# A change to a kernel

A Trainium2 kernel in raw Bass. Each change is traced through the code before it is run; then its result is given, and at the end why.

## The inputs

From the reference program:

~~~python
D_MODEL = 1024
BATCH = 1
SEQ = 1024
DEPTH = 2
CTX_LEN = 256
GRID_W = 64
D_MIX = D_MODEL
N_GROUPS = 4
GROUP_W = D_MIX // N_GROUPS
HEAD_DIM = 64
GROUP_HEADS = GROUP_W // HEAD_DIM
NORM_EPS = 1e-6
CONV_W = GROUP_W
MLA_HEADS = GROUP_HEADS
MLA_NOPE = HEAD_DIM
MLA_ROPE = HEAD_DIM // 2
MLA_QK = MLA_NOPE + MLA_ROPE
MLA_V = HEAD_DIM
MLA_W = MLA_HEADS * MLA_V
KV_RANK = D_MODEL // 8
ROPE_BASE = 10000.0
Q_BLOCK = 128
RWKV_HEADS = GROUP_HEADS
RWKV_N = HEAD_DIM
RWKV_W = GROUP_W
DECAY_LORA = 64
ICLR_LORA = 64
GATE_LORA = 128
RWKV_GN_EPS = 64e-5
RET_HEADS = GROUP_HEADS
RET_DK = HEAD_DIM
RET_DV = HEAD_DIM
RET_W = GROUP_W
RET_CHUNK = 128
RET_THETA_BASE = 10000.0
N_EXP = 16
CAP_FACTOR = 2
EXP_FF = D_MODEL
COLS_CONV = 3 * CONV_W
COLS_MLA = MLA_HEADS * MLA_QK + KV_RANK + MLA_ROPE
COLS_RWKV = 3 * RWKV_W + DECAY_LORA + ICLR_LORA + GATE_LORA
COLS_RET = 4 * RET_W
IN_COLS = COLS_CONV + COLS_MLA + COLS_RWKV + COLS_RET
~~~

The reference program's inputs, by name, type and shape:

~~~text
x: float32 [1, 1024, 1024]
c: float32 [1, 1024]
ctx: float32 [1, 256, 1024]
c_ctx: float32 [1024]
w_ada: float32 [2, 1024, 6144]
b_ada: float32 [2, 6144]
g_norm1: float32 [2, 1024]
g_norm2: float32 [2, 1024]
w_in: float32 [2, 1024, 3360]
w_out: float32 [2, 1024, 1024]
conv_w: float32 [2, 3, 256]
g_out_conv: float32 [2, 256]
g_kv_norm: float32 [2, 128]
w_uk: float32 [2, 128, 256]
w_uv: float32 [2, 128, 256]
g_q_norm: float32 [2, 96]
g_k_norm: float32 [2, 96]
g_out_mla: float32 [2, 256]
rwkv_mu: float32 [2, 1024]
rwkv_w0: float32 [2, 2, 256]
rwkv_w2: float32 [2, 2, 64, 256]
rwkv_a0: float32 [2, 2, 256]
rwkv_a2: float32 [2, 2, 64, 256]
rwkv_g2: float32 [2, 128, 256]
rwkv_k_k: float32 [2, 256]
rwkv_k_a: float32 [2, 256]
rwkv_r_k: float32 [2, 256]
g_ln_x: float32 [2, 256]
g_ret_norm: float32 [2, 256]
w_router: float32 [2, 1024, 16]
b_router: float32 [2, 16]
w_gate: float32 [2, 16, 1024, 1024]
w_up: float32 [2, 16, 1024, 1024]
w_down: float32 [2, 16, 1024, 1024]
~~~

## The kernel

This version passes the check below. Parts that the changes do not touch are left out, as marked.

~~~python
from contextlib import ExitStack
import numpy as np
import concourse.bass as bass
from concourse import mybir
ALU = mybir.AluOpType
ACT = mybir.ActivationFunctionType
F32 = mybir.dt.float32
I32 = mybir.dt.int32
U32 = mybir.dt.uint32
AX_X = mybir.AxisListType.X
P = 128
D = 1024
KT = D // P
CTX, SEQ = 256, 1024
# ... lines 15 to 21 left out
HD = 64
H = 4
# ... lines 24 to 26 left out
NE, FF = 16, 1024
CAPX, CAPC = 2 * SEQ // NE, 2 * CTX // NE
# ... lines 29 to 40 left out
    def up(self, n=1):
        self.made += n
        return self.sem, n
    def at(self, k):
        return self.sem, self.base + k
# ... lines 46 to 64 left out
def linker(eng, sig):
    def link(ins):
        ins.then_inc(*sig.up())
        eng.wait_ge(sig.sem, sig.made)
    return link
# ... lines 70 to 74 left out
    after, from_ = i[:, None] % CH > j[None, :], i[:, None] % CH >= j[None, :]
# ... lines 76 to 93 left out
    sc = HD ** -0.5
# ... lines 95 to 108 left out
    tok = np.arange(SEQ, dtype=f)
# ... lines 110 to 141 left out
        self.nc, self.g, self.I, self.blocks, self.bank, self.ring = nc, g, I, blocks, bank, ring
# ... lines 143 to 145 left out
        self.rows = self.bias
        sg = g.sg
        self.w_in, self.b_in = [sg(f"mod_in{i}") for i in range(ring)], sg("mod_bias_in")
        self.summed, self.used, self.ready, self.stored = sg("mod_mm"), sg("mod_used"), sg("mod_ready"), sg("stored")
# ... lines 150 to 161 left out
    def product(self, pe, j):
        b, k = divmod(j, MOD_LOADS)
        pe.wait_ge(*self.w_in[j % self.ring].at(16 * (j // self.ring + 1)))
        if k == 0 and b:
            pe.wait_ge(*self.used.at(b))
        for q in range(4):
            ins = self.nc.tensor.matmul(self.g.ps[32 * q:32 * q + 32, self.bank, :], self.g.cond[:, k], self.w[:, j % self.ring, q],
                                        start=(k == 0), stop=(k == KT - 1))
        ins.then_inc(*self.summed.up())
# ... lines 171 to 183 left out
    sg, ps, hT = g.sg, g.ps, g.hT
    with ExitStack() as cx:
        sb = Bufs(nc, cx, f"n{l}")
# ... lines 187 to 194 left out
        first, NW, RW = l == 0, 4, 3
# ... lines 196 to 203 left out
        tr, ev_a, ev_d, coef, chain = sg("transposed"), sg("evac_a"), sg("evac_d"), sg("coef"), sg("dve_chain")
# ... lines 205 to 348 left out
def stage_project(nc, g, I, l, M, need_ctx):
    sg, ps, hT, yT = g.sg, g.ps, g.hT, g.yT
# ... lines 351 to 368 left out
    NB, RW, RO = 6, 3, 6
# ... lines 370 to 373 left out
        sb = Bufs(nc, cx, f"p{l}")
# ... lines 375 to 380 left out
        cw, go, gm = sb("cw", [P, 3, 2]), sb("go", [P, 2]), sb("gm", [P, 2])
        w_in = [sg(f"w_slot{i}") for i in range(RW)]
        st = [sg(f"out_slot{i}") for i in range(RO)]
        mm, ev, small, chain = sg("mm_done"), [sg("evac_a"), sg("evac_d")], sg("small_in"), sg("dve_chain")
# ... lines 385 to 572 left out
    sg, ps, hT = g.sg, g.ps, g.hT
# ... lines 574 to 578 left out
        sb = Bufs(nc, cx, f"m{l}")
# ... lines 580 to 595 left out
        small, tabs_in, chain = sg("small_in"), sg("mla_tabs"), sg("dve_chain")
# ... lines 597 to 819 left out
def stage_mla_attend(nc, g, I, l, S, need_ctx):
    sg, ps, yT = g.sg, g.ps, g.yT
# ... lines 822 to 840 left out
    with ExitStack() as cx:
        sb = Bufs(nc, cx, f"a{l}")
# ... lines 843 to 849 left out
        chain, pw_in = sg("dve_chain"), sg("rw_g")
        sc, mxd, ex, tg = sg("at_sc"), sg("at_mx"), sg("at_ex"), sg("at_st")
        te_a, te_d, pv, ote = sg("evac_a"), sg("evac_d"), sg("at_pv"), sg("at_ote")
        otr, od, ytr, ye = sg("at_otr"), sg("at_od"), sg("transposed"), sg("at_ye")
# ... lines 854 to 858 left out
        with nc.Block() as block:
# ... lines 860 to 928 left out
            def _(dve):
                link = linker(dve, chain)
                for s in range(NU + 8):
# ... lines 932 to 936 left out
                    if s < NU:
                        dve.wait_ge(*sc.at(s + 1))
                        b = SB[s % 2]
                        src = ps[:, b:b + 3, :].rearrange("p b n -> p (b n)")[:, 0:units[s][2] * P]
# ... lines 941 to 950 left out
            def _(act):
                for s in range(NU + 8):
# ... lines 953 to 962 left out
                    if s < NU:
                        act.wait_ge(*mxd.at(s + 1))
                        b = SB[s % 2]
                        src = ps[:, b:b + 3, :].rearrange("p b n -> p (b n)")[:, 0:units[s][2] * P]
# ... lines 967 to 985 left out
def stage_retention(nc, g, I, l, R_rwkv, need_ctx):
    sg, ps, yT = g.sg, g.ps, g.yT
    t_first = 0 if need_ctx else NCT
    with ExitStack() as cx:
        sb = Bufs(nc, cx, f"r{l}")
# ... lines 991 to 1003 left out
        dm = sb("dm", [P, H, P])
# ... lines 1005 to 1013 left out
        z_in, small, chain = [sg(f"w_slot{i}") for i in range(2)], sg("small_in"), sg("dve_chain")
# ... lines 1015 to 1149 left out
        sg.settle(stage_over=False)
        sc, ptd, om, sqd, od, ytr, ye, sbd = (sg(n) for n in ("at_sc", "at_ex", "at_pv", "at_ote", "normed", "transposed", "evac_a", "rt_sb"))
# ... lines 1152 to 1277 left out
def bank(ps, b, w):
    return ps[:, b:b + (w + 511) // 512, :].rearrange("p b n -> p (b n)")[:, 0:w]
def stage_rwkv_prep(nc, g, I, l, R, p):
    sg, ps, M = g.sg, g.ps, R["M"]
# ... lines 1282 to 1289 left out
    NB = 2 * NT
    DBANKS, RING = ((6, 7), (3, 4)), ((0, 1), (2, 5))
    bkd, dm, cd, rm, ru, rs = ([sg(f"rw_{n}{d}") for d in range(2)] for n in ("bkd", "dmm", "cmp", "spr", "rmul", "rsub"))
# ... lines 1293 to 1295 left out
    sqd, wm, am, ssm, acted, gxd, gd, exd, chain = (sg(n) for n in ("sq_done", "rw_wm", "rw_am", "rw_ssm", "evac_a", "rw_gx",
# ... lines 1297 to 1304 left out
    with nc.Block() as block:
# ... lines 1306 to 1318 left out
        def _(pe):
            def product(b, lhsT, rhs, spans):
                for s, (t0, tw) in enumerate(spans):
                    ins = nc.tensor.matmul(ps[:, b + s, 0:tw], lhsT, rhs[:, t0:t0 + tw], start=True, stop=True)
                return ins
# ... lines 1324 to 1478 left out
def stage_rwkv_scan(nc, g, I, l, R, p, need_ctx):
    sg, ps, M, yT = g.sg, g.ps, R["M"], g.yT
# ... lines 1481 to 1485 left out
    with ExitStack() as cx:
        sb = Bufs(nc, cx, f"s{l}{p}")
# ... lines 1488 to 1495 left out
        S = [sb(f"S{d}", [P, 3, CH]) for d in DD]
# ... lines 1497 to 1501 left out
        p1, um, nl, ts, tx = sig("p1"), sig("um"), sig("nl"), sig("ts"), sig("tx")
        xm, xe, tm, wm, we, mv, mve = sig("xm"), sig("xe"), sig("tm"), sig("wm"), sig("we"), sig("mv"), sig("mve")
        umm, ue, smm, su, ye = sig("umm"), sig("ue"), sig("smm"), sig("su"), sig("ye")
        chain = sg("dve_chain")
# ... lines 1506 to 1512 left out
        def rows(d, s, a):
            return BT[0 if a == 3 else d][:, order[d][s], a]
        with nc.Block() as block:
# ... lines 1516 to 1623 left out
            def _(dve):
# ... lines 1625 to 1652 left out
                def masked(d, s):
                    dve.wait_ge(*p1[d].at(s + 1))
                    nc.vector.tensor_tensor(UM[d][:, s % 2].rearrange("p h a n -> p h (a n)"), ps[:, LV[d]:LV[d] + 2, 0:4 * CH],
                                            R["masks"][:, d].rearrange("p a n -> p (a n)").unsqueeze(1).broadcast_to([P, 2, 4 * CH]),
                                            ALU.mult).then_inc(*um[d].up())
# ... lines 1658 to 1699 left out
            def _(pool):
                for s in range(NT):
# ... lines 1702 to 1710 left out
                    for v in range(NLV):
                        for d in DD:
                            pool.wait_ge(*um[d].at(s + 1))
# ... lines 1714 to 1718 left out
            def _(act):
# ... lines 1720 to 1725 left out
                def x_out(d, s, v):
                    act.wait_ge(*xm[d].at(s * NLV + v + 1))
                    nc.scalar.copy(X[d][:].rearrange("p u n -> p (u n)"), ps[:, LV[d], 0:P]).then_inc(*xe[d].up())
                def mv_out(d, s):
                    act.wait_ge(*mv[d].at(s + 1))
                    nc.scalar.copy(MV[d][:], ps[:, LV[d] + 1, 0:P]).then_inc(*mve[d].up())
# ... lines 1732 to 1743 left out
def load_w_out(sp, g, I, l, k, done):
    sp.dma_start(g.M[:, k, 0:D], I["w_out"][l, k * P:(k + 1) * P]).then_inc(*done.up(16))
def stage_rwkv_out(nc, g, I, l, R, need_ctx):
    sg, ps, M = g.sg, g.ps, R["M"]
# ... lines 1748 to 1752 left out
    with ExitStack() as cx:
        sb = Bufs(nc, cx, f"ro{l}")
        br = sb("br", [P, 2, P])
        eps = sb("eps", [P, 1])
        mm, ycd, sqd, brd, lnd, bond, chain = (sg(n) for n in ("mm_done", "normed", "sq_done", "coef", "ln_done", "rw_g", "dve_chain"))
        w_in = sg("small_in")
        with nc.Block() as block:
            @block.sync
            def _(sp):
                for k in W_EARLY:
                    load_w_out(sp, g, I, l, k, w_in)
                sp.wait_ge(*w_in.at(16 * len(W_EARLY)))
# ... lines 1765 to 1828 left out
def stage_out(nc, g, I, l, need_ctx):
    sg, ps, yT = g.sg, g.ps, g.yT
    tiles = list(range(0 if need_ctx else NCT, NT))
    with ExitStack() as cx:
        sb = Bufs(nc, cx, f"o{l}")
        rows = sb("rows", [P, 2, 3, D])
# ... lines 1835 to 1839 left out
        h2 = sb("h2", [P, 2, D])
        hT2 = sb("hT2", [P, KT, P])
# ... lines 1842 to 1850 left out
        w_in, small, x_in, chain = sg("w_slot2"), sg("small_in"), [sg(f"w_slot{i}") for i in range(2)], sg("dve_chain")
        om, xd, sqd, hd, tr, te = sg("mm_done"), sg("coef"), sg("sq_done"), sg("normed"), sg("transposed"), sg("evac_a")
        lm, lgd, exd, afd, at, ae = sg("ro_lm"), sg("ro_lg"), sg("ro_ex"), sg("ro_aff"), sg("ro_at"), sg("ro_ae")
        xs, hs = [sg(f"out_slot{i}") for i in range(2)], [sg(f"out_slot{2 + i}") for i in range(2)]
        with nc.Block() as block:
            @block.sync
            def _(sp):
                for k in W_LATE:
                    load_w_out(sp, g, I, l, k, w_in)
                for s in range(2):
                    for n, c in enumerate((2, 3, 4)):
                        sp.dma_start(rows[:, s, n], row(g.mod[l, s, c * D:(c + 1) * D])).then_inc(*small.up(16))
# ... lines 1863 to 1879 left out
            def _(pool):
                for n, t in enumerate(tiles):
                    ts = slice(n * P, (n + 1) * P)
                    pool.wait_ge(*xd.at(n + 1))
                    pool.dma_start(g.sum_rows(l)[ts], xo[:, n % 2]).then_inc(*xs[n % 2].up(16))
                    pool.wait_ge(*g.vr.at(n + 1))
                    nc.gpsimd.tensor_tensor(st[:, 1:2], st[:, 1:2], g.mhalf[:, 0:1], ALU.pow).then_inc(*g.rq.up())
                    pool.wait_ge(*hd.at(n + 1))
                    pool.dma_start(g.h2[ts], h2[:, n % 2]).then_inc(*hs[n % 2].up(16))
# ... lines 1889 to 1891 left out
            def _(pe):
                def proj(n, ks):
# ... lines 1894 to 1896 left out
                    for i in ks:
                        k = KO[i]
                        if n == 0 and k == W_LATE[0]:
                            pe.wait_ge(*w_in.at(16 * len(W_LATE)))
# ... lines 1901 to 1905 left out
                def turned(n):
                    pe.wait_ge(*hd.at(n + 1))
# ... lines 1908 to 1919 left out
                def by_expert(n):
                    pe.wait_ge(*afd.at(n + 1))
                    nc.tensor.transpose(ps[0:NE, 7, P:2 * P], ex[:], g.ident).then_inc(*at.up())
# ... lines 1923 to 1940 left out
            def _(dve):
# ... lines 1942 to 1945 left out
                def rows_out(n):
# ... lines 1947 to 1949 left out
                    if n >= 2:
                        dve.wait_ge(*xs[n % 2].at(16 * (n // 2)))
                    link(nc.vector.tensor_tensor(xo[:, n % 2], bank(ps, 2 * (n % 2), D), rows[:, s, 0], ALU.mult))
                    nc.vector.tensor_tensor(xo[:, n % 2], xo[:, n % 2], xi_[:, n % 2], ALU.add).then_inc(*xd.up())
                def second_norm(n):
                    s = 1 if tiles[n] < NCT else 0
                    dve.wait_ge(*sqd.at(n + 1))
                    nc.vector.tensor_scalar(st[:, 1:2], st[:, 0:1], 1.0 / D, EPS, ALU.mult, ALU.add).then_inc(*g.vr.up())
                    dve.wait_ge(*g.rq.at(n + 1))
                    if n >= 2:
                        dve.wait_ge(*hs[n % 2].at(16 * (n // 2)))
                    link(nc.vector.scalar_tensor_tensor(h2[:, n % 2], xo[:, n % 2], st[:, 1:2], rows[:, s, 2], ALU.mult, ALU.mult))
                    nc.vector.tensor_tensor(h2[:, n % 2], h2[:, n % 2], rows[:, s, 1], ALU.add).then_inc(*hd.up())
                def softmax(n):
# ... lines 1964 to 1966 left out
                    nc.vector.tensor_scalar(lg[:], lg[:], st[:, 2:3], None, ALU.subtract).then_inc(*lgd.up())
# ... lines 1968 to 1988 left out
            def _(act):
                N = len(tiles)
                for n in range(N + 1):
# ... lines 1992 to 1996 left out
                    if n >= 1:
                        act.wait_ge(*lgd.at(n))
                        nc.scalar.activation(ex[:], lg[:], ACT.Exp, accum_out=st[:, 3:4]).then_inc(*exd.up())
                    if n < N:
# ... lines 2001 to 2012 stand in the diff
    NP = 64 + NE if need_ctx else 32 + NE
    A, B, C = slice(0, NE), slice(32, 32 + NE), slice(64, 64 + NE)
    t0 = float(CTX if need_ctx else 0)
    with ExitStack() as cx:
        sb = Bufs(nc, cx, f"k{l}")
# ... lines 2018 to 2024 left out
        small, found, tr, te, fl, chain = sg("small_in"), sg("normed"), sg("transposed"), sg("evac_d"), sg("coef"), sg("dve_chain")
        with nc.Block() as block:
            @block.sync
            def _(sp):
                sp.dma_start(flip[:], g.C["flip"]).then_inc(*small.up(16))
                for j in range(MOE_RW):
                    load_expert_part(sp, g, I, l, j)
            @block.vector
            def _(dve):
                link = linker(dve, chain)
# ... lines 2035 to 2050 left out
                nc.vector.tensor_tensor(g.gate[:, 0], tt[:, 0, A], ps[:, 1, 0:NE], ALU.max)
                link(nc.vector.tensor_tensor(sel[:], tt[:, 0, A], ps[:, 1, 0:NE], ALU.is_ge))
                link(nc.vector.tensor_tensor(dif[:], tt[:, 1, A], ps[:, 1, NE:2 * NE], ALU.subtract))
                link(nc.vector.tensor_tensor(dif[:], dif[:], sel[:], ALU.mult))
                link(nc.vector.tensor_tensor(dif[:], dif[:], ps[:, 1, NE:2 * NE], ALU.add))
                nc.vector.tensor_copy(g.tok[:, 0], dif[:])
                if need_ctx:
                    nc.vector.tensor_copy(g.gate[0:CAPC, 1], tt[0:CAPC, 0, C])
                    nc.vector.tensor_copy(g.tok[0:CAPC, 1], tt[0:CAPC, 1, C])
                    for q in range(4):
                        nc.vector.tensor_scalar(g.tok4[32 * q:32 * q + 32], ps[32 * q:32 * q + 32, 2, 0:NE], 4.0, float(q), ALU.mult, ALU.add)
                    nc.vector.tensor_copy(g.gate4[:], ps[:, 2, NE:2 * NE])
            @block.tensor
            def _(pe):
                pe.wait_ge(*small.at(16))
                pe.wait_ge(*found.at(1))
                nc.tensor.transpose(ps[:, 0, 0:NP], val[:], g.ident[0:NP, 0:NP])
                nc.tensor.transpose(ps[:, 0, NP:2 * NP], idf[:], g.ident[0:NP, 0:NP]).then_inc(*tr.up())
                for q in range(4 if need_ctx else 0):
                    nc.tensor.matmul(ps[32 * q:32 * q + 32, 2, 0:NE], idf[C, 0:CAPC], g.ident[C, C], start=True, stop=True)
                    nc.tensor.matmul(ps[32 * q:32 * q + 32, 2, NE:2 * NE], val[C, 0:CAPC], g.ident[C, C], start=True, stop=True)
                pe.wait_ge(*te.at(1))
                for i in range(2):
                    ins = nc.tensor.matmul(ps[:, 1, i * NE:(i + 1) * NE], flip[:], tt[:, i, B], start=True, stop=True)
                ins.then_inc(*fl.up())
        sg.settle()
# ... lines 2077 to 2109 stand in the diff
                sp.dma_start(rows[:], row(g.mod[l, 0, 5 * D:6 * D])).then_inc(*small.up(16))
                if need_ctx:
                    for q in range(4):
# ... lines 2113 to 2305 stand in the diff
def build(nc, I, C, out, dbg=None):
    g = Core()
    g.nc = nc
    kind = "Internal"
    def dram(name, shape):
        if dbg is not None and name in dbg:
            return nc.dram_tensor("out_dbg_" + name, shape, F32, kind="ExternalOutput").ap()
        return nc.dram_tensor(name, shape, F32, kind=kind).ap()
    g.mod = dram("mod_rows", [DEPTH, 2, 6 * D])
    g.x = dram("x_rows", [T, D])
    g.h2 = dram("h2_rows", [T, D])
# ... lines 2317 to 2326 left out
    with ExitStack() as ctx:
        g.sg = Signals(ctx, nc)
        fixed = Bufs(nc, ctx, "all")
        g.ps = ctx.enter_context(nc.psum_tensor("ps", [P, 8, 512], F32))
        tabs = fixed("tabs", [P, 3, P])
        g.ident, g.ones, g.blk = tabs[:, 0], tabs[:, 1], tabs[:, 2]
        g.aff = fixed("aff", [64 + NE, SEQ // 2])
        g.tok = fixed("tok", [P, 2, NE], I32)
        g.gate = fixed("gate", [P, 2, NE])
        g.tok4 = fixed("tok4", [P, NE], I32)
        g.gate4 = fixed("gate4", [P, NE])
# ... lines 2338 to 2354 left out
        for l in range(DEPTH):
            need_ctx = l < DEPTH - 1
            with ExitStack() as lay:
                g.yT = lay.enter_context(nc.sbuf_tensor(f"yT{l}", [P, KT, T], F32))
                M = g.M = lay.enter_context(nc.sbuf_tensor(f"M{l}", [P, 8, T], F32))
                with ExitStack() as mix:
# ... lines 2361 to 2377 left out
                    for p in range(2):
                        with ExitStack() as pr:
# ... lines 2380 to 2386 left out
                                ob = Bufs(nc, one, f"ro{l}{p}")
                                R["dsel"] = ob("dsel", [P, DB + 2])
                                R.update((n, ob(n, [P, 2, T])) for n in ("SG", "GX"))
                                stage_rwkv_prep(nc, g, I, l, R, p)
# ... lines 2391 to 2397 stand in the diff
        'w_uk', 'w_uv', 'g_q_norm', 'g_k_norm', 'g_out_mla', 'rwkv_mu', 'rwkv_w0', 'rwkv_w2', 'rwkv_a0', 'rwkv_a2', 'rwkv_g2',
        'rwkv_k_k', 'rwkv_k_a', 'rwkv_r_k', 'g_ln_x', 'g_ret_norm', 'w_router', 'b_router', 'w_gate', 'w_up', 'w_down']
def kernel(**inputs):
    import numpy as _np
# ... lines 2402 to 2405 left out
    arrays, I, C = {}, {}, {}
# ... lines 2407 to 2409 left out
        I[name] = nc.dram_tensor(f"in_{name}_dram", a.shape, _mybir.dt.from_np(a.dtype), kind="ExternalInput").ap()
# ... lines 2411 to 2413 left out
    out = nc.dram_tensor("out_0_dram", (1, SEQ, D), F32, kind="ExternalOutput").ap()
# ... lines 2415 to 2417 left out
~~~

## The check

Each version is built for the chip and then run in the instruction-level simulator with its race detector on. The run must end, and the outputs must be finite and agree with the reference within bounds. A version can fail by a data race, a semaphore race, a deadlock, NaN or inf, wrong values, a read of memory that it has not written, or a refusal by the build. The simulator fills memory that was never written with NaN and refuses most reads of bytes that still belong to an earlier tile.

## Change 1, to the kernel above

~~~diff
--- before.py
+++ after.py
@@ -2001,12 +2001,16 @@
                         act.wait_ge(*tr.at(n + 1))
                         nc.scalar.copy(hT2[:].rearrange("p k n -> p (k n)"), bank(ps, 4, D)).then_inc(*te.up())
         sg.settle()
-MOE_RW = 8
-MOE_PARTS = [(e, m, half) for e in range(NE) for m in range(3) for half in range(2)]
+MOE_RW = 16
+MOE_ORDER = [("g11", 0), ("u11", 0), ("g21", 0), ("u21", 0), ("g12", 0), ("u12", 0), ("g22", 0), ("u22", 0),
+             ("d0", -1), ("d1", -1), ("d2", -1), ("d3", -1)]
+MOE_PARTS = [(name, e + d) for e in range(NE + 1) for name, d in MOE_ORDER if 0 <= e + d < NE]
+PART_AT = {part: j for j, part in enumerate(MOE_PARTS)}
 def load_expert_part(sp, g, I, l, j):
-    e, m, half = MOE_PARTS[j]
-    src = I[("w_gate", "w_up", "w_down")[m]][l, e].rearrange("(k p) f -> p k f", p=P)[:, 4 * half:4 * half + 4]
-    sp.dma_start(g.moe_w[:, j % MOE_RW], src).then_inc(*g.sg(f"w_slot{j % MOE_RW}").up(16))
+    name, e = MOE_PARTS[j]
+    half, c = divmod(int(name[1]), 2) if name[0] == "d" else (int(name[1]) - 1, int(name[2]) - 1)
+    src = I[{"g": "w_gate", "u": "w_up", "d": "w_down"}[name[0]]][l, e].rearrange("(k p) f -> p k f", p=P)
+    sp.dma_start(g.moe_w[:, j % MOE_RW], src[:, 4 * half:4 * half + 4, 512 * c:512 * c + 512]).then_inc(*g.sg(f"w_slot{j % MOE_RW}").up(16))
 def stage_topk(nc, g, I, l, need_ctx):
     sg, ps = g.sg, g.ps
     HALF = SEQ // 2
@@ -2077,33 +2081,53 @@
 def stage_moe(nc, g, I, l, need_ctx):
     sg, ps = g.sg, g.ps
     RW, w = MOE_RW, g.moe_w
-    XB = 2 if need_ctx else 4
+    A_, B_, C_, D_, CB, CD, YB = 0, 1, 2, 3, 4, 5, 6
+    P1, P2, P6, P5, P7, P4, P3 = range(1, 8)
+    S1, S2, S3, S4 = range(4)
+    C11, C22, C21, C12 = range(1, 5)
+    HF = P // 2
     with ExitStack() as cx:
         sb = Bufs(nc, cx, f"e{l}")
-        xe = sb("xe", [P, 3, D])
-        xT = sb("xT", [P, KT, P])
+        xe = sb("xe", [P, 2, D])
+        xT = sb("xT", [P, 2, KT, P])
+        xs = sb("xs", [P, 4, 4, HF])
+        t2 = sb("t2", [P, 2, 4, 512])
+        part = sb("part", [P, 2, 512])
+        cb = sb("cb", [P, 2, 2, 512])
         hid = sb("hid", [P, FF])
         hT2 = sb("hT2", [P, KT, P])
-        ye = sb("ye", [P, 2, D])
+        ye = sb("ye", [P, D])
         rows = sb("rows", [P, D])
         small = sg("small_in")
         w_in = [sg(f"w_slot{i}") for i in range(RW)]
-        ga, sc = [sg(f"moe_gather{b}") for b in range(3)], sg("moe_scatter")
-        gm, um, dm = sg("moe_gm"), sg("moe_um"), sg("moe_dm")
-        xtr, xte, xtd, si, hd, htr, hte, htd, yd = (sg(n) for n in ("moe_xtr", "moe_xte", "moe_xtd", "moe_silu", "moe_hid", "moe_htr", "moe_hte",
-                                                                    "moe_htd", "moe_ye"))
+        ga, sc = [sg(f"moe_gather{b}") for b in range(2)], sg("moe_scatter")
+        pm, td, xsd, tcd, cd = sg("moe_pm"), sg("moe_wsum"), sg("moe_xsum"), sg("moe_part"), sg("moe_join")
+        xtr, xte, hs, hd, htr, he, dm, yd = (sg(n) for n in ("moe_xtr", "moe_xte", "moe_silu", "moe_hid", "moe_htr", "moe_hte", "moe_dm", "moe_ye"))
+        chain, achain = sg("dve_chain"), sg("moe_achain")
         if need_ctx:
-            xc = sb("xc", [CAPC, 3, D])
+            xc = sb("xc", [CAPC, D])
             xTc = sb("xTc", [P, KT, CAPC])
             gu = sb("gu", [P, 512])
-            gs = sb("gs", [P, 4, 2, CAPC])
             hTc = sb("hTc", [P, 4, 2, CAPC])
-            yc = sb("yc", [P, 2, 256])
+            yc = sb("yc", [P, 256])
             rowc = sb("rowc", [P, 256])
-            gac, scc = [sg(f"moe_cgather{b}") for b in range(3)], sg("moe_cscatter")
+            gac, scc = sg("moe_cgather0"), sg("moe_cscatter")
             cgu, cev, ctr, cgs, chd, dmc, ydc = (sg(n) for n in ("moe_cgu", "moe_cev", "moe_ctr", "moe_cgs", "moe_chd", "moe_cdm", "moe_cye"))
             xtrc, xtec = sg("moe_cxtr"), sg("moe_cxte")
         dst = g.sum_rows(l)
+        def quarter(name, e):
+            return w[:, PART_AT[name, e] % RW]
+        def quarter_in(eng, name, e):
+            j = PART_AT[name, e]
+            eng.wait_ge(*w_in[j % RW].at(16 * (j // RW)))
+        def product_at(e, p):
+            return pm.at(7 * e + p)
+        def joined_at(e, c):
+            return cd.at(4 * e + c)
+        def tokens(e, k, r):
+            return xT[:, e % 2, 4 * k:4 * k + 4, r * HF:(r + 1) * HF]
+        def out_of(c):
+            return cb[:, {C11: 0, C12: 0, C21: 1, C22: 1}[c], {C11: 0, C21: 0, C12: 1, C22: 1}[c]]
         with nc.Block() as block:
             @block.sync
             def _(sp):
@@ -2113,193 +2137,320 @@
                         sp.dma_start(rowc[32 * q:32 * q + 32], g.mod[l, 1, 5 * D + 256 * q:5 * D + 256 * q + 256].partition_broadcast(32)) \
                             .then_inc(*small.up(16))
                 for j in range(RW, len(MOE_PARTS)):
-                    eo, mo, half = MOE_PARTS[j - RW]
-                    if mo < 2 and need_ctx:
-                        sp.wait_ge(*cgu.at(eo + 1))
-                    elif mo == 0:
-                        sp.wait_ge(*gm.at(2 * eo + half + 1))
-                    elif mo == 1:
-                        sp.wait_ge(*um.at(2 * eo + 2))
-                    elif need_ctx:
-                        sp.wait_ge(*dmc.at(eo + 1))
+                    name, eo = MOE_PARTS[j - RW]
+                    if name[0] == "d":
+                        if need_ctx:
+                            sp.wait_ge(*dmc.at(eo + 1))
+                        else:
+                            sp.wait_ge(*dm.at(4 * eo + int(name[1]) + 1))
                     else:
-                        sp.wait_ge(*dm.at(2 * eo + half + 1))
+                        sp.wait_ge(*product_at(eo, {"11": P5, "12": P7, "21": P4, "22": P3}[name[1:]]))
                     load_expert_part(sp, g, I, l, j)
             @block.gpsimd
             def _(pool):
                 def gather(e):
-                    if e >= 3:
-                        pool.wait_ge(*xtr.at(e - 2))
-                    pool.indirect_dma_start(xe[:, e % 3], None, g.h2, bass.IndirectOffsetOnAxis(ap=g.tok[:, 0, e:e + 1], axis=0)) \
-                        .then_inc(*ga[e % 3].up(16))
-                    if need_ctx:
-                        if e >= 3:
-                            pool.wait_ge(*xtrc.at(e - 2))
-                        pool.indirect_dma_start(xc[:, e % 3], None, g.h2, bass.IndirectOffsetOnAxis(ap=g.tok[0:CAPC, 1, e:e + 1], axis=0)) \
-                            .then_inc(*gac[e % 3].up(16))
+                    if e >= 2:
+                        pool.wait_ge(*xtr.at(2 * (e - 2) + 2))
+                    pool.indirect_dma_start(xe[:, e % 2], None, g.h2, bass.IndirectOffsetOnAxis(ap=g.tok[:, 0, e:e + 1], axis=0)) \
+                        .then_inc(*ga[e % 2].up(16))
+                def gather_context(e):
+                    if e >= 1:
+                        pool.wait_ge(*xtrc.at(e))
+                    pool.indirect_dma_start(xc[:], None, g.h2, bass.IndirectOffsetOnAxis(ap=g.tok[0:CAPC, 1, e:e + 1], axis=0)) \
+                        .then_inc(*gac.up(16))
                 gather(0)
+                if need_ctx:
+                    gather_context(0)
                 gather(1)
+                if need_ctx:
+                    gather_context(1)
                 for e in range(NE):
                     if e + 2 < NE:
                         gather(e + 2)
+                        if need_ctx:
+                            gather_context(e + 2)
                     pool.wait_ge(*yd.at(e + 1))
                     if e:
                         pool.wait_ge(*sc.at(16 * e))
-                    pool.indirect_dma_start(dst, bass.IndirectOffsetOnAxis(ap=g.tok[:, 0, e:e + 1], axis=0), ye[:, e % 2], None,
+                    pool.indirect_dma_start(dst, bass.IndirectOffsetOnAxis(ap=g.tok[:, 0, e:e + 1], axis=0), ye[:], None,
                                             compute_op=ALU.add).then_inc(*sc.up(16))
                     if need_ctx:
                         pool.wait_ge(*ydc.at(e + 1))
                         if e:
                             pool.wait_ge(*scc.at(16 * e))
                         pool.indirect_dma_start(dst.rearrange("t (q f) -> (t q) f", q=4), bass.IndirectOffsetOnAxis(ap=g.tok4[:, e:e + 1], axis=0),
-                                                yc[:, e % 2], None, compute_op=ALU.add).then_inc(*scc.up(16))
+                                                yc[:], None, compute_op=ALU.add).then_inc(*scc.up(16))
                 pool.wait_ge(*sc.at(16 * NE))
                 if need_ctx:
                     pool.wait_ge(*scc.at(16 * NE))
             @block.tensor
             def _(pe):
-                def part(e, m, half):
-                    j = 6 * e + 2 * m + half
-                    pe.wait_ge(*w_in[j % RW].at(16 * (j // RW)))
-                    return w[:, j % RW]
-                def x_transposes(e):
-                    pe.wait_ge(*ga[e % 3].at(16 * (e // 3 + 1)))
-                    for k in range(KT):
-                        ins = nc.tensor.transpose(ps[:, XB + k // 4, (k % 4) * P:(k % 4 + 1) * P], xe[:, e % 3, k * P:(k + 1) * P], g.ident)
+                def x_transposes(e, half):
+                    if half == 0:
+                        pe.wait_ge(*ga[e % 2].at(16 * (e // 2 + 1)))
+                        if e >= 2:
+                            pe.wait_ge(*he.at(2 * (e - 2) + 1))
+                    else:
+                        pe.wait_ge(*xte.at(2 * e + 1))
+                    for k in range(4):
+                        ins = nc.tensor.transpose(ps[:, C_, k * P:(k + 1) * P], xe[:, e % 2, (4 * half + k) * P:(4 * half + k + 1) * P], g.ident)
                     ins.then_inc(*xtr.up())
                 def c_transposes(e):
-                    pe.wait_ge(*gac[e % 3].at(16 * (e // 3 + 1)))
+                    pe.wait_ge(*gac.at(16 * (e + 1)))
+                    if e:
+                        pe.wait_ge(*xtec.at(e))
+                    if e >= 2:
+                        pe.wait_ge(*ydc.at(e - 1))
                     for k in range(KT):
-                        ins = nc.tensor.transpose(ps[:, 4, k * CAPC:(k + 1) * CAPC], xc[:, e % 3, k * P:(k + 1) * P], g.ident[0:CAPC, 0:CAPC])
+                        ins = nc.tensor.transpose(ps[:, CD, 256 + k * CAPC:256 + (k + 1) * CAPC], xc[:, k * P:(k + 1) * P], g.ident[0:CAPC, 0:CAPC])
                     ins.then_inc(*xtrc.up())
-                x_transposes(0)
+                def product(b, x, weights, first):
+                    for k in range(4):
+                        for q in range(2):
+                            ins = nc.tensor.matmul(ps[HF * q:HF * q + HF, b, :], x[:, k], weights[q][:, k], start=(first and k == 0), stop=(k == 3),
+                                                   skip_group_check=True)
+                    ins.then_inc(*pm.up())
+                def raw(e, name):
+                    for m in "gu":
+                        quarter_in(pe, m + name, e)
+                    return [quarter(m + name, e) for m in "gu"]
+                def summed(e, name):
+                    return [quarter(m + name, e) for m in "gu"]
+                def first_products(e):
+                    pe.wait_ge(*xte.at(2 * e + 1))
+                    if e:
+                        pe.wait_ge(*tcd.at(3 * e))
+                    product(A_, tokens(e, 0, 0), raw(e, "11"), True)
+                    pe.wait_ge(*xte.at(2 * e + 2))
+                    if e:
+                        pe.wait_ge(*joined_at(e - 1, C11))
+                    product(B_, tokens(e, 1, 0), raw(e, "21"), True)
+                def context_products(e):
+                    pe.wait_ge(*xtec.at(e + 1))
+                    if e:
+                        pe.wait_ge(*chd.at(e))
+                    for half in range(2):
+                        parts = [raw(e, f"{half + 1}1"), raw(e, f"{half + 1}2")]
+                        for k in range(4):
+                            for q in range(4):
+                                ins = nc.tensor.matmul(ps[32 * q:32 * q + 32, CB, :], xTc[:, 4 * half + k], parts[q % 2][q // 2][:, k],
+                                                       start=(half == 0 and k == 0), stop=(half == 1 and k == 3))
+                    ins.then_inc(*cgu.up())
+                def context_turned(e):
+                    pe.wait_ge(*cev.at(e + 1))
+                    for i in range(4):
+                        ins = nc.tensor.transpose(ps[:, CB, i * P:(i + 1) * P], gu[:, i * P:(i + 1) * P], g.ident)
+                    ins.then_inc(*ctr.up())
+                def other_products(e):
+                    more = e + 1 < NE
+                    pe.wait_ge(*tcd.at(3 * e + 1))
+                    pe.wait_ge(*xsd.at(4 * e + S2 + 1))
+                    pe.wait_ge(*td.at(8 * e + 4))
+                    product(A_, xs[:, S2], [t2[:, 0], t2[:, 1]], False)
+                    if more:
+                        x_transposes(e + 1, 0)
+                    if e:
+                        pe.wait_ge(*he.at(2 * e))
+                    product(D_, xs[:, S1], summed(e, "11"), True)
+                    if more:
+                        x_transposes(e + 1, 1)
+                        if need_ctx:
+                            c_transposes(e + 1)
+                    pe.wait_ge(*tcd.at(3 * e + 2))
+                    pe.wait_ge(*xsd.at(4 * e + S3 + 1))
+                    pe.wait_ge(*td.at(8 * e + 6))
+                    product(A_, xs[:, S3], summed(e, "12"), False)
+                    if more:
+                        pe.wait_ge(*xte.at(2 * e + 4))
+                    pe.wait_ge(*td.at(8 * e + 8))
+                    product(C_, tokens(e, 1, 1), summed(e, "21"), True)
+                    pe.wait_ge(*joined_at(e, C22))
+                    pe.wait_ge(*xsd.at(4 * e + S4 + 1))
+                    product(D_, xs[:, S4], summed(e, "22"), False)
+                x_transposes(0, 0)
+                x_transposes(0, 1)
                 if need_ctx:
                     c_transposes(0)
+                first_products(0)
+                if need_ctx:
+                    context_products(0)
+                    context_turned(0)
                 for e in range(NE):
-                    pe.wait_ge(*xte.at(e + 1))
-                    pe.wait_ge(*xtd.at(e + 1))
-                    for half in range(2):
-                        wp = part(e, 0, half)
-                        for c in range(2):
-                            for k in range(4):
-                                ins = nc.tensor.matmul(ps[:, c, :], xT[:, 4 * half + k], wp[:, k, c * 512:(c + 1) * 512],
-                                                       start=(half == 0 and k == 0), stop=(half == 1 and k == 3))
-                        ins.then_inc(*gm.up())
-                    for c in range(2):
-                        for half in range(2):
-                            wp = part(e, 1, half)
-                            for k in range(4):
-                                ins = nc.tensor.matmul(ps[:, 2 + c, :], xT[:, 4 * half + k], wp[:, k, c * 512:(c + 1) * 512],
-                                                       start=(half == 0 and k == 0), stop=(half == 1 and k == 3))
-                        ins.then_inc(*um.up())
-                    if need_ctx:
-                        pe.wait_ge(*xtec.at(e + 1))
-                        for half in range(2):
-                            wg, wu = part(e, 0, half), part(e, 1, half)
-                            for k in range(4):
-                                for q in range(4):
-                                    ins = nc.tensor.matmul(ps[32 * q:32 * q + 32, 4, :], xTc[:, 4 * half + k],
-                                                           (wg, wu)[q // 2][:, k, (q % 2) * 512:(q % 2 + 1) * 512],
-                                                           start=(half == 0 and k == 0), stop=(half == 1 and k == 3))
-                        ins.then_inc(*cgu.up())
-                    elif e + 1 < NE:
-                        x_transposes(e + 1)
+                    other_products(e)
+                    if e + 1 < NE:
+                        first_products(e + 1)
+                        if need_ctx:
+                            context_products(e + 1)
                     for k in range(KT):
                         if k % 4 == 0:
                             pe.wait_ge(*hd.at(2 * e + 1 + k // 4))
-                        ins = nc.tensor.transpose(ps[:, k // 4, (k % 4) * P:(k % 4 + 1) * P], hid[:, k * P:(k + 1) * P], g.ident)
+                        ins = nc.tensor.transpose(ps[:, C_ + k // 4, (k % 4) * P:(k % 4 + 1) * P], hid[:, k * P:(k + 1) * P], g.ident)
                         if k % 4 == 3:
                             ins.then_inc(*htr.up())
-                    if need_ctx and e + 1 < NE:
-                        x_transposes(e + 1)
                     if e:
                         pe.wait_ge(*yd.at(e))
                     for half in range(2):
-                        wp = part(e, 2, half)
-                        pe.wait_ge(*(htd if half else hte).at(e + 1))
+                        pe.wait_ge(*he.at(2 * e + half + 1))
                         for c in range(2):
+                            name = f"d{2 * half + c}"
+                            quarter_in(pe, name, e)
                             for k in range(4):
-                                ins = nc.tensor.matmul(ps[:, 6 + c, :], hT2[:, 4 * half + k], wp[:, k, c * 512:(c + 1) * 512],
+                                ins = nc.tensor.matmul(ps[:, YB + c, :], hT2[:, 4 * half + k], quarter(name, e)[:, k],
                                                        start=(half == 0 and k == 0), stop=(half == 1 and k == 3))
-                        ins.then_inc(*dm.up())
+                            ins.then_inc(*dm.up())
                     if need_ctx:
-                        pe.wait_ge(*cev.at(e + 1))
+                        pe.wait_ge(*chd.at(e + 1))
                         if e:
                             pe.wait_ge(*ydc.at(e))
-                        for i in range(4):
-                            ins = nc.tensor.transpose(ps[:, 5, i * P:(i + 1) * P], gu[:, i * P:(i + 1) * P], g.ident)
-                        ins.then_inc(*ctr.up())
-                        if e + 1 < NE:
-                            c_transposes(e + 1)
-                        pe.wait_ge(*chd.at(e + 1))
                         for half in range(2):
-                            wp = part(e, 2, half)
                             for i in range(4):
                                 for q in range(4):
-                                    ins = nc.tensor.matmul(ps[32 * q:32 * q + 32, 5, 0:256], hTc[:, i, half], wp[:, i, 256 * q:256 * q + 256],
+                                    ins = nc.tensor.matmul(ps[32 * q:32 * q + 32, CD, 0:256], hTc[:, i, half],
+                                                           quarter(f"d{2 * half + q // 2}", e)[:, i, 256 * (q % 2):256 * (q % 2) + 256],
                                                            start=(half == 0 and i == 0), stop=(half == 1 and i == 3))
                         ins.then_inc(*dmc.up())
+                        if e + 1 < NE:
+                            context_turned(e + 1)
             @block.scalar
             def _(act):
-                def x_copy(e):
-                    act.wait_ge(*xtr.at(e + 1))
-                    nc.scalar.copy(xT[:, 0:4].rearrange("p k n -> p (k n)"), ps[:, XB]).then_inc(*xte.up())
+                link = linker(act, achain)
+                def x_copy(e, half):
+                    act.wait_ge(*xtr.at(2 * e + half + 1))
+                    nc.scalar.copy(xT[:, e % 2, 4 * half:4 * half + 4].rearrange("p k n -> p (k n)"), ps[:, C_]).then_inc(*xte.up())
                 def c_copy(e):
                     act.wait_ge(*xtrc.at(e + 1))
-                    nc.scalar.copy(xTc[:].rearrange("p k n -> p (k n)"), ps[:, 4, 0:KT * CAPC]).then_inc(*xtec.up())
-                x_copy(0)
+                    nc.scalar.copy(xTc[:].rearrange("p k n -> p (k n)"), ps[:, CD, 256:256 + KT * CAPC]).then_inc(*xtec.up())
+                def partial(e, p, i):
+                    act.wait_ge(*product_at(e, p))
+                    if p == P1 and e:
+                        act.wait_ge(*joined_at(e - 1, C21))
+                    if p == P6 and e:
+                        act.wait_ge(*joined_at(e - 1, C12))
+                    if p == P7:
+                        act.wait_ge(*joined_at(e, C11))
+                    nc.scalar.copy(part[:, i], ps[:, A_]).then_inc(*tcd.up())
+                def gate(e, c):
+                    act.wait_ge(*joined_at(e, c))
+                    r, n = (0, 0) if c == C11 else (0, 1) if c == C12 else (1, 0) if c == C21 else (1, 1)
+                    return nc.scalar.activation(hid[HF * r:HF * r + HF, 512 * n:512 * n + 512], out_of(c)[0:HF], ACT.Silu)
+                def context_copy(e):
+                    act.wait_ge(*cgu.at(e + 1))
+                    nc.scalar.copy(gu[:], ps[:, CB]).then_inc(*cev.up())
+                def context_gate(e):
+                    act.wait_ge(*ctr.at(e + 1))
+                    if e:
+                        act.wait_ge(*dmc.at(e))
+                    nc.scalar.activation(hTc[:], ps[:, CB].rearrange("p (i q n) -> p i q n", i=4, q=4)[:, :, 0:2], ACT.Silu).then_inc(*cgs.up())
+                x_copy(0, 0)
+                x_copy(0, 1)
                 if need_ctx:
                     c_copy(0)
+                partial(0, P1, 0)
+                if need_ctx:
+                    context_copy(0)
+                    context_gate(0)
                 for e in range(NE):
-                    act.wait_ge(*gm.at(2 * e + 2))
-                    for c in range(2):
-                        nc.scalar.activation(hid[:, c * 512:(c + 1) * 512], ps[:, c], ACT.Silu).then_inc(*si.up())
-                    if need_ctx:
-                        act.wait_ge(*cgu.at(e + 1))
-                        nc.scalar.copy(gu[:], ps[:, 4]).then_inc(*cev.up())
-                    elif e + 1 < NE:
-                        x_copy(e + 1)
-                    act.wait_ge(*htr.at(2 * e + 1))
-                    nc.scalar.copy(hT2[:, 0:4].rearrange("p k n -> p (k n)"), ps[:, 0]).then_inc(*hte.up())
-                    if need_ctx:
-                        if e + 1 < NE:
-                            x_copy(e + 1)
-                        act.wait_ge(*ctr.at(e + 1))
-                        nc.scalar.activation(gs[:], ps[:, 5].rearrange("p (i q n) -> p i q n", i=4, q=4)[:, :, 0:2], ACT.Silu).then_inc(*cgs.up())
-                        if e + 1 < NE:
+                    more = e + 1 < NE
+                    partial(e, P6, 1)
+                    if more:
+                        x_copy(e + 1, 0)
+                        x_copy(e + 1, 1)
+                        if need_ctx:
                             c_copy(e + 1)
+                    partial(e, P7, 0)
+                    gate(e, C11)
+                    link(gate(e, C22))
+                    link(gate(e, C21))
+                    nc.scalar.copy(out_of(C21)[0:HF], out_of(C11)[HF:P]).then_inc(*hs.up())
+                    gate(e, C12)
+                    nc.scalar.copy(out_of(C22)[0:HF], out_of(C12)[HF:P]).then_inc(*hs.up())
+                    if more:
+                        partial(e + 1, P1, 0)
+                        if need_ctx:
+                            context_copy(e + 1)
+                    for half in range(2):
+                        act.wait_ge(*htr.at(2 * e + half + 1))
+                        nc.scalar.copy(hT2[:, 4 * half:4 * half + 4].rearrange("p k n -> p (k n)"), ps[:, C_ + half]).then_inc(*he.up())
+                    if more and need_ctx:
+                        context_gate(e + 1)
             @block.vector
             def _(dve):
-                def x_copy(e):
-                    dve.wait_ge(*xtr.at(e + 1))
-                    nc.vector.tensor_copy(xT[:, 4:8].rearrange("p k n -> p (k n)"), ps[:, XB + 1]).then_inc(*xtd.up())
-                x_copy(0)
+                def token_sums(e):
+                    dve.wait_ge(*xte.at(2 * e + 2))
+                    if e:
+                        dve.wait_ge(*product_at(e - 1, P3))
+                    for i, (a, b, op) in enumerate(((tokens(e, 0, 1), tokens(e, 1, 1), ALU.add),
+                                                    (xs[:, S1], tokens(e, 0, 0), ALU.subtract),
+                                                    (tokens(e, 0, 0), tokens(e, 0, 1), ALU.subtract),
+                                                    (tokens(e, 1, 0), xs[:, S2], ALU.subtract))):
+                        if i in (S2, S4):
+                            dve.wait_ge(*xsd.at(4 * e + i))
+                        nc.vector.tensor_tensor(xs[:, i], a, b, op).then_inc(*xsd.up())
+                def weight_sums(e, i):
+                    if i == 0:
+                        dve.wait_ge(*product_at(e, P2))
+                        if need_ctx:
+                            dve.wait_ge(*cgu.at(e + 1))
+                    for q, m in enumerate("gu"):
+                        b11, b12, b21, b22 = (quarter(m + n, e) for n in ("11", "12", "21", "22"))
+                        if i == 0:
+                            quarter_in(dve, m + "12", e)
+                        if i == 1:
+                            quarter_in(dve, m + "22", e)
+                        if i in (1, 3):
+                            dve.wait_ge(*td.at(8 * e + 2 * (i - 1 if i == 1 else 1) + q + 1))
+                        if i == 3:
+                            dve.wait_ge(*td.at(8 * e + 3 + q))
+                        to, a, b = ((b11, b12, b11), (t2[:, q], b22, b11), (b12, b22, b12), (b21, t2[:, q], b21))[i]
+                        nc.vector.tensor_tensor(to, a, b, ALU.subtract).then_inc(*td.up())
+                def joined(e, c):
+                    dve.wait_ge(*product_at(e, {C11: P2, C22: P5, C21: P4, C12: P3}[c]))
+                    dve.wait_ge(*tcd.at(3 * e + {C11: 1, C12: 2, C21: 3, C22: 3}[c]))
+                    b = {C11: B_, C22: D_, C21: C_, C12: D_}[c]
+                    nc.vector.tensor_tensor(out_of(c), part[:, 1 if c == C12 else 0], ps[:, b],
+                                            ALU.subtract if c == C21 else ALU.add).then_inc(*cd.up())
+                def hidden(e, n):
+                    dve.wait_ge(*hs.at(2 * e + n + 1))
+                    h = slice(512 * n, 512 * n + 512)
+                    nc.vector.tensor_tensor(hid[:, h], hid[:, h], cb[:, 1, n], ALU.mult).then_inc(*hd.up())
+                def context_hidden(e):
+                    dve.wait_ge(*cgs.at(e + 1))
+                    nc.vector.tensor_tensor(hTc[:], hTc[:], ps[:, CB].rearrange("p (i q n) -> p i q n", i=4, q=4)[:, :, 2:4], ALU.mult) \
+                        .then_inc(*chd.up())
+                token_sums(0)
+                for i in range(4):
+                    weight_sums(0, i)
+                if need_ctx:
+                    context_hidden(0)
+                joined(0, C11)
                 dve.wait_ge(*small.at(80 if need_ctx else 16))
                 for e in range(NE):
-                    for c in range(2):
-                        dve.wait_ge(*um.at(2 * e + c + 1))
-                        dve.wait_ge(*si.at(2 * e + c + 1))
-                        h = slice(c * 512, (c + 1) * 512)
-                        nc.vector.tensor_tensor(hid[:, h], hid[:, h], ps[:, 2 + c], ALU.mult).then_inc(*hd.up())
-                    if not need_ctx and e + 1 < NE:
-                        x_copy(e + 1)
-                    dve.wait_ge(*htr.at(2 * e + 2))
-                    nc.vector.tensor_copy(hT2[:, 4:8].rearrange("p k n -> p (k n)"), ps[:, 1]).then_inc(*htd.up())
-                    if need_ctx and e + 1 < NE:
-                        x_copy(e + 1)
-                    dve.wait_ge(*dm.at(2 * e + 2))
-                    if e >= 2:
-                        dve.wait_ge(*sc.at(16 * (e - 1)))
-                    nc.vector.scalar_tensor_tensor(ye[:, e % 2], bank(ps, 6, D), g.gate[:, 0, e:e + 1], rows[:], ALU.mult, ALU.mult).then_inc(*yd.up())
+                    more = e + 1 < NE
+                    joined(e, C22)
+                    joined(e, C21)
+                    hidden(e, 0)
+                    joined(e, C12)
+                    hidden(e, 1)
+                    if more:
+                        token_sums(e + 1)
+                        for i in range(3):
+                            weight_sums(e + 1, i)
+                    dve.wait_ge(*dm.at(4 * e + 4))
+                    if e:
+                        dve.wait_ge(*sc.at(16 * e))
+                    nc.vector.scalar_tensor_tensor(ye[:], bank(ps, YB, D), g.gate[:, 0, e:e + 1], rows[:], ALU.mult, ALU.mult).then_inc(*yd.up())
+                    if more:
+                        weight_sums(e + 1, 3)
                     if need_ctx:
-                        dve.wait_ge(*cgs.at(e + 1))
-                        nc.vector.tensor_tensor(hTc[:], gs[:], ps[:, 5].rearrange("p (i q n) -> p i q n", i=4, q=4)[:, :, 2:4], ALU.mult) \
-                            .then_inc(*chd.up())
                         dve.wait_ge(*dmc.at(e + 1))
-                        if e >= 2:
-                            dve.wait_ge(*scc.at(16 * (e - 1)))
-                        nc.vector.scalar_tensor_tensor(yc[:, e % 2], ps[:, 5, 0:256], g.gate4[:, e:e + 1], rowc[:], ALU.mult, ALU.mult) \
+                        if e:
+                            dve.wait_ge(*scc.at(16 * e))
+                        nc.vector.scalar_tensor_tensor(yc[:], ps[:, CD, 0:256], g.gate4[:, e:e + 1], rowc[:], ALU.mult, ALU.mult) \
                             .then_inc(*ydc.up())
+                        if more:
+                            context_hidden(e + 1)
+                    if more:
+                        joined(e + 1, C11)
         sg.settle()
 class Core:
     pass
@@ -2391,7 +2542,7 @@
                             stage_rwkv_scan(nc, g, I, l, R, p, need_ctx)
                     stage_rwkv_out(nc, g, I, l, R, need_ctx)
                 stage_out(nc, g, I, l, need_ctx)
-            with nc.sbuf_tensor(f"moe_w{l}", [P, MOE_RW, 4, 1024], F32) as g.moe_w:
+            with nc.sbuf_tensor(f"moe_w{l}", [P, MOE_RW, 4, 512], F32) as g.moe_w:
                 stage_topk(nc, g, I, l, need_ctx)
                 stage_moe(nc, g, I, l, need_ctx)
 _INS = ['x', 'c', 'ctx', 'c_ctx', 'w_ada', 'b_ada', 'g_norm1', 'g_norm2', 'w_in', 'w_out', 'conv_w', 'g_out_conv', 'g_kv_norm',
~~~

### Trace

**Step 1. Inventory.**
- Hunk 1: `MOE_RW` 8 → 16. Parts become quarters `[P,4,512]`, ordered by `MOE_ORDER`. `PART_AT` maps (name, expert) to j. `w_slot8` to `w_slot15` appear.
- Hunk 2: banks A_=0, B_=1, C_=2, D_=3, CB=4, CD=5, YB=6,7. New buffers are `xs`, `t2`, `part`, `cb`; xe and ye shrink, xT doubles. Semaphores become pm, td, xsd, tcd, cd, he, hs and achain.
- Hunk 3: every queue is rewritten. The gate and up products become seven products on 2×2 blocks, with token halves of 64.
- Hunk 4: `moe_w` becomes `[P,16,4,512]`.

**Step 2. Is the algebra right?** Tokens give A11=(0,0), A12=(1,0), A21=(0,1), A22=(1,1) in `tokens(e,k,r)`. The sums are S1=A21+A22, S2=S1−A11, S3=A11−A21, S4=A12−S2. The weights are T1=b12−b11 (in b11), T2=b22−T1 (in t2), T3=b22−b12 (in b12), T4=T2−b21 (in b21). Bank A_ holds P1, then P1+P6, then P1+P6+P7. `joined` gives C11=P1+P2, C22=U3+P5, C21=U3−P4, C12=U2+(P5+P3). These match Winograd's form. `part[1]` keeps U2 for C12 and `part[0]` takes U3.

**Step 3. Accumulation bits.** P6 and P7 have `first=False` on A_, and P3 has it on D_. PSUM notes in the Trainium skill say a later matmul adds where bits are set, and that ScalarE or VectorE reads do not alter them. Between P1 and P7 nothing else writes A_; between P5 and P3 nothing else writes D_. The two q groups start in separate quadrants (0–63, 64–127), so neither start clears the other.

**Step 4. Part numbers.** Expert 0 g/u are j 0–7; expert e≥1 g/u start at 12e−4. d0–d3 start at 16+12e for e≤14, and at 188 for e=15. There are 192 parts. `quarter_in` waits `16 * (j // RW)`, the old form, with the first fill made in `stage_topk` before its settle. Settle's body is left out. Loads agree: "21" is k half 1, column half 0; "d2" is half 1, c 0.

**Step 5. Slot release.** j=16,17 wait P5(0); 18,19 P4(0); 20,21 P7(0); 22,23 P3(0); 24,25 P5(1). Could DVE still read b11 when P5 ends? T2 reads it, and PE waited `td.at(8 * e + 4)` before P6. T3 is covered by 8e+6, T4 by 8e+8. Context reads are earlier on PE, and DVE waits `cgu` before changing b11. For the middle, g11(e+1) is j=8+12e, replacing d0(e−2), whose down product is over. Last: j=188–191 replace 172–175, which are d0–d3 of 13? That is 16+12·13=172, so they wait for down(13), which precedes down(15).

**Step 6. Unloaded or raw quarters.** Layer 1 has no PE wait for "12" or "22". DVE runs `quarter_in` for both, and PE's td waits carry that order. For "21" DVE has no load wait, but P2 follows PE's `raw(e, "21")`.

**Step 7. td and xsd counts.** i=0 makes 8e+1,2; i=1 waits 8e+1+q; i=3 waits 8e+3+q for t2. S2 waits xsd 4e+1, S4 waits 4e+3. These same-engine reads after writes are covered. Overwriting xs and t2 follows `product_at(e - 1, P3)`.

**Step 8. Banks A_, B_.** P1(e) waits tcd 3e, the U3 copy. P6 waits 3e+1, P7 3e+2. P2 waits C11 of e−1. `part[0]`: the P7 copy waits C11(e), P1(e+1) waits C21(e), which is after C22. `part[1]` waits C12(e−1). C22 waits tcd 3e+3, as required.

**Step 9. Banks C_, D_.** x_transposes(e+1,0) waits he 2(e−1)+1, the last reader of C_. The second half waits xte of the first. P4 waits xte 2e+4. P5 waits he 2e. P3 waits C22. Hidden transposes into C_ wait hd 2e+1, after DVE's C21; into D_ they wait hd 2e+2, after C12. At e=15, `more` is false, but PE already waited he 30.

**Step 10. Context banks.** CD carries output in 0:256 and transposes in 256:512. c_transposes(e+1) waits ydc(e), so DVE has left the bank. Context down(e) comes after `xtec.at(e + 2)` on PE, so ACT has left it. CB is rewritten after chd; its transposes wait cev; DVE reads it after cgs. Index check: q//2 selects gate or up and q%2 the column half; `d{2*half+q//2}` with 256·(q%2) gives columns 256q.

**Step 11. hid and cb.** ACT writes `hid[64:128]` from partitions 0–63, with starts 0 and 64. The copy into `out_of(C21)[0:HF]` overwrites what gate(C21) reads; `link` closes it, and likewise for C22. DVE's `hidden` reads the upper half of cb[:,1,n], its own write; hs came after ACT waited for that join. The C12 gate has no increment, but the following ACT copy does, and ScalarE is a strict FIFO. joined(e+1,C11) follows hs(2e+1).

**Step 12. DMA buffers.** gather(e) waits xtr 2e−2, both halves. One xc: gather_context(e) waits xtrc e, and c_transposes waits `gac.at(16 * (e + 1))`, so no two gathers are in flight on gac. ye and yc wait for sc and scc at 16e before rewriting. xT slot reuse goes through PE order and xsd.

**Step 13. Deadlock.** Start: PE transposes, P1, P2, context product; ACT copies and gates; DVE sums, context_hidden(0), C11. Trip e: P6; ACT copies; P5, transposes, P7, P4; ACT U3; DVE C22; P3; gates and hidden; first products e+1; down; yd; context down; turned; gate; hidden. Pool's gather_context(e+2) needs c_transposes(e+1), which needs ydc(e), and scatter e−1 was issued in the previous trip. Each wait points backwards. Last trip drops only `more` work.

**Step 14. Space.** moe_w stays 131072 B. Layer 0 buffers: xe 8192, xT 8192, xs 4096, t2 16384, part 4096, cb 8192, hid, hT2, ye, rows 16384: 65536. Context: 4096+1024+2048+1024+1024+1024 = 10240. Sum 206848. Shown fixed tensors: 1536+2048+128+128+64+64 = 3968, giving 210816. Against about 212,800, about 2,000 B remain for fixed tensors in left-out lines, such as cond and mhalf. The printed lines do not overflow. The semaphore total cannot be formed.

**Step 15. Weighing.** No ordering or algebra fault was found. The riskiest new access is the in-place T1 over b11, closed by `dve.wait_ge(*product_at(e, P2))` and the `cgu` wait. What remains is space or semaphores in left-out lines, the builder's view of `skip_group_check`, and fp32 cancellation. The forecast is a pass.

Verdict before the run: it passes the check (chance of passing: 79 in 100).

### Result

The version passed the check. It also gave the right result on a Trainium2 chip.

## Why change 1 passed

A near version failed with a data race:

~~~text
PsumBankConflict: PSUM bank conflict (core 0): PE WRITE(ps) and the earlier DVE READ(ps) both use PSUM bank 5, partitions 0-31, and nothing orders them: the earlier instruction is DVE instruction #1445 and engine PE is only synchronized with DVE instructions through #1439.
[cut]
~~~

From that version to this one:

~~~diff
--- before.py
+++ after.py
@@ -2200,4 +2200,6 @@
                     if e:
                         pe.wait_ge(*xtec.at(e))
+                    if e >= 2:
+                        pe.wait_ge(*ydc.at(e - 1))
                     for k in range(KT):
                         ins = nc.tensor.transpose(ps[:, CD, 256 + k * CAPC:256 + (k + 1) * CAPC], xc[:, k * P:(k + 1) * P], g.ident[0:CAPC, 0:CAPC])
~~~

The easiest place to break is bank `CD` (5), which holds two things. The context down product writes columns 0:256, DVE reads them to make `yc`, and `c_transposes` writes from column 256 on. Disjoint columns do not help: PSUM notes in the Trainium skill forbid two engines in one bank and quadrant at once, reads included.

In trip e, PE calls `c_transposes(e + 1)` inside `other_products(e)`. The last read of the down result of expert e−1 raises `ydc` to e. With its argument e+1, `pe.wait_ge(*ydc.at(e - 1))` waits for exactly e. The first two calls need no wait, as no down product has been issued.

Without the line, PE's other waits before the transposes do not cover that read. `td.at(8 * e + 4)` is met before DVE reaches the `yc` instruction. `xtec` orders only the ACT copy. The `ydc.at(e)` wait before the down product comes later on PE. The near version's message says this: a PE write meets a DVE read of bank 5 at partitions 0-31, with PE synchronized only through #1439 and the read being #1445. The likely pair is a `c_transposes` write and the `yc` read.

In the older kernel `c_transposes` wrote bank 4 while the output stayed in bank 5, so the banks kept them apart.

The trace in hindsight. The forecast was right. Step 10 decided it: `c_transposes(e+1) waits ydc(e), so DVE has left the bank`, which is the line the near version lacked. The trace ranked the in-place T1 over b11 as riskiest, while the run shows the shared bank 5 to be a live hazard. The byte sum of 210816 and the 192 parts recount correctly. Step 4 rested on the left-out body of settle, step 14 on left-out fixed tensors and the semaphore total, and step 15 left `skip_group_check` open. The build and the pass settle those doubts, and the fp32 cancellation of the seven-product form stayed within the check's bounds and was right on the chip.

To carry over. When a change packs a second use into unused columns of a PSUM bank, check that each engine reading or writing there is ordered after every other engine's last access to the same bank and quadrant, and evaluate the wait's count with the argument actually passed.
